# A change to a kernel

A Trainium2 kernel in raw Bass. Each change is traced through the code before it is run; then its result is given, and at the end why.

## The inputs

From the reference program:

~~~python
D_MODEL = 1024
BATCH = 1
SEQ = 512
DEPTH = 1
GRID_W = 64
CTX_LEN = 256
MLA_HEADS = 8
QK_NOPE = 64
QK_ROPE = 32
QK_DIM = QK_NOPE + QK_ROPE
V_DIM = 64
Q_LORA = 384
KV_LORA = 256
ROPE_THETA = 10000.0
Q_BLOCK = 128
F_GROUPS = 4
F_GROUP_DIM = 128
D_F = F_GROUPS * F_GROUP_DIM
OFF_Q = 0
OFF_KV = OFF_Q + Q_LORA
OFF_KPE = OFF_KV + KV_LORA
OFF_F = OFF_KPE + QK_ROPE
OFF_GA = OFF_F + D_F
OFF_GB = OFF_GA + D_MODEL
N_IN = OFF_GB + D_MODEL
N_EXPERTS = 16
D_EXPERT = 512
CAPACITY_FACTOR = 2
EPS = 1e-6
LRU_HEADS = 16
LRU_HEAD_DIM = 64
D_LRU = LRU_HEADS * LRU_HEAD_DIM
SC_GROUPS = 8
SC_GROUP_DIM = 64
D_SC = SC_GROUPS * SC_GROUP_DIM
D_MIX = D_LRU + D_SC
D_IN = 2 * D_LRU + 3 * D_SC
LRU_CONV_WIDTH = 4
SC_CONV_WIDTH = 3
RG_C = 8.0
D_FF = 3 * D_MODEL
FFN_CONV_WIDTH = 3
_drawn_inputs = setup_inputs
def setup_inputs(seed=0):
    out = dict(first_inputs(seed))
    for name, value in second_inputs(seed + 1).items():
        if name != "x":
            out[name + "_2"] = value
    return out
def setup_inputs(seed=0):
    import zlib
    import numpy as np
    out = dict(_drawn_inputs(seed))
    spreads = {}
    factors = {'ctx': 5.746,
     'c_ctx': 4.001,
     'b_mod': 3.425,
     'norm1_g': 8.0,
     'q_a_norm_g': 8.0,
     'kv_a_norm_g': 8.0,
     'w_q_up': 3.367,
     'q_norm_g': 8.0,
     'k_norm_g': 8.0,
     'norm2_g': 7.982,
     'norm1_g_2': 3.651,
     'lru_ba_2': 64.0,
     'lru_bx_2': 64.0,
     'norm2_g_2': 22.408,
     'final_g_2': 7.484,
     'lru_conv_b_2': 8.0}
    for name, (base, spread) in spreads.items():
        noise = np.random.default_rng([zlib.crc32(name.encode()), seed]).standard_normal(out[name].shape)
        drawn = base * np.exp(spread * noise) if base else spread * noise
        out[name] = __import__('jax').numpy.asarray(drawn.astype(out[name].dtype))
    for name, factor in factors.items():
        out[name] = (out[name] * factor).astype(out[name].dtype)
    return out
~~~

## The kernel

This version passes the check below. Parts that the changes do not touch are left out, as marked.

~~~python
import concourse.bass as bass
from concourse import mybir
from contextlib import ExitStack
F32 = mybir.dt.float32
F32R = mybir.dt.float32r
I32 = mybir.dt.int32
ALU = mybir.AluOpType
ACT = mybir.ActivationFunctionType
AX = mybir.AxisListType
P = 128
T = 512
TC = 256
TK = T + TC
D = 1024
KD = D // P
EPS = 1e-6
H = 8
# ... lines 18 to 24 left out
TT = T // P
# ... lines 26 to 29 left out
PAIRS = NE // 2
LRU = 8
SC = 4
FF = 3072 // P
QUARTERS = 4
FQ = FF // QUARTERS
# ... lines 36 to 42 left out
B = 128
# ... lines 44 to 58 left out
        self.at = {}
    def add(self, *name):
        assert name not in self.at, name
        self.at[name] = len(self.at)
# ... lines 63 to 68 left out
        self.tiles = Order()
        self.bank, self.freed, self.prev = [], [], []
# ... lines 71 to 75 left out
    def phase(self, nb):
        self.nb, self.start = nb, len(self.tiles)
# ... lines 78 to 92 left out
    def freed_count(self, t):
        return self.freed[t][1]
def section_start(name, split_only):
    n = 0
    for s, k, split in SECTIONS:
# ... lines 98 to 103 left out
    for _, k, split in SECTIONS:
# ... lines 105 to 110 left out
SPLIT0 = {s: section_start(s, True) for s, _, sp in SECTIONS if sp}
RAW_N = {s: sum(k for _, k, _ in SECTIONS[:i]) for i, (s, _, _) in enumerate(SECTIONS)}
RAW0 = {s: section_start(s, False) for s, _, sp in SECTIONS}
LAST_SPLIT = SPLIT0["w_in_2"]
# ... lines 115 to 119 left out
def blocks(base, first, count, width=B):
    return range(base + first // CH, base + (first + count * width - 1) // CH + 1)
# ... lines 122 to 163 left out
SPLITS = split_steps()
# ... lines 165 to 172 stand in the diff
    for g in range(4):
# ... lines 174 to 249 left out
    def combine(i, j):
# ... lines 251 to 257 left out
    for i in range(PAIRS):
# ... lines 259 to 269 left out
        p.add("act_t", i, by=("act_t_done", i + 1), bank=2)
# ... lines 271 to 295 stand in the diff
    p.phase(5)
    for q in range(QUARTERS):
# ... lines 298 to 303 left out
PLAN = make_plan()
TILE = PLAN.tiles
LAST = PLAN.last_user
NSPLIT = len(RAW_OF_SPLIT)
def split_due(c):
    n = RAW_OF_SPLIT[c] - NRAW
# ... lines 310 to 316 stand in the diff
SPLIT_DUE = [split_due(c) for c in range(NSPLIT)]
FFN0 = TILE["ff_g", 0, 0]
FFN_TILES = 2 * FQ + KD
FFN_CHUNKS = 9
def build(nc, stream, cols_d, x_d, ctx_d, router_d, wab_d, rope_d, rot_d, dftc_d, ident_d, iota_d, out):
    with ExitStack() as ctx:
        base = 16512
        def at(name, kb, shape, dt=F32):
            return nc.alloc_sbuf_tensor_at(name, shape, dt, offset=base + int(kb * 1024))
        def sem(name):
            return ctx.enter_context(nc.semaphore(name))
# ... lines 328 to 331 left out
        R = 80
        x1 = at("x1", R + 96, [P, KD, T])
        cols = at("cols", R + 122.75, [P, NCOLS])
        mod = at("mod", R + 124.25, [P, 48, 2])
# ... lines 336 to 349 left out
        h_hi = at("h_hi", R + 0, [P, KD, T], F32R)
        h_lo = at("h_lo", R + 16, [P, KD, T], F32R)
# ... lines 352 to 401 left out
        m_hi = at("m_hi", R + 0, [P, KD, T], F32R)
# ... lines 403 to 408 stand in the diff
        h2t = at("h2t", R + 56, [P, TT, D])
# ... lines 410 to 418 left out
        slots = at("slots", R + 118, [NE, T])
# ... lines 420 to 425 left out
        aff_m = at("aff_m", R + 122.5625, [P, TT])
# ... lines 427 to 439 stand in the diff
        sc_c = at("sc_c", R + 112, [P, T])
        sc_cx = at("sc_cx", R + 114, [P, T])
        sc_acc = at("sc_acc", R + 116, [P, T])
# ... lines 443 to 458 stand in the diff
        ex_used = sem("ex_used")
# ... lines 460 to 462 left out
        w_lo_done = sem("w_lo_done")
        tile_full = sem("tile_full")
        freed_act = sem("freed_act")
        freed_dve = sem("freed_dve")
        hi_done = sem("hi_done")
        lo_done = sem("lo_done")
# ... lines 469 to 473 left out
        modb_done = sem("modb_done")
# ... lines 475 to 480 left out
        sq_done = sem("sq_done")
        sq_summed = sem("sq_summed")
        pre_done = sem("pre_done")
# ... lines 484 to 490 left out
        resid_done = sem("resid_done")
# ... lines 492 to 494 left out
        bc_full = sem("bc_full")
# ... lines 496 to 504 left out
        silu_e = sem("silu_e")
        act_done = sem("act_done")
        act_t_done = sem("act_t_done")
        conv_done = sem("conv_done")
        a_sq_done = sem("a_sq_done")
# ... lines 510 to 517 left out
        sp_done = sem("sp_done")
# ... lines 519 to 528 stand in the diff
        def bank(*name):
            return psum[:, PLAN.bank[TILE[name]], :]
        def full(eng, *name):
            eng.wait_ge(tile_full, TILE[name] + 1)
        @block.sync
        def _(sp):
# ... lines 535 to 547 left out
            def refill(n):
                split, k = CHUNKS[n - NRAW]
# ... lines 550 to 562 left out
                    sp.wait_ge(tile_full, LAST["split", LAST_SPLIT - NHL + (m - NRAW) // 2] + 1)
# ... lines 564 to 573 left out
        def _(pool):
            nc.gpsimd.memset(ones[:], 1.0).then_inc(ones_done, 1)
            def lo(c, slot, raw_slot):
# ... lines 577 to 582 stand in the diff
                for t in range(TT):
# ... lines 584 to 610 left out
            def modulation_b():
# ... lines 612 to 614 left out
                def chunk(i, c):
                    slot = (n + c) % NRAW
                    pool.wait_ge(raw_full[slot], i * 16 + 16 * ((n + c) // NRAW + 1))
                    for m in range(2):
                        w = raw[:, slot, m * KD * B:(m + 1) * KD * B].rearrange("p (k c) -> p k c", k=KD)
                        ins = nc.gpsimd.tensor_tensor(w, w, x_cond, ALU.mult)
# ... lines 621 to 641 left out
        def _(pe):
            mm = nc.tensor.matmul
            seen = [0]
            def open_tile(*name):
                t = TILE[name]
                prev = PLAN.prev[t]
                if prev is not None:
                    pe.wait_ge(freeing[PLAN.freed[prev][0]], PLAN.freed_count(prev))
                return psum[:, PLAN.bank[t], :]
            def weights(base, off, width):
                c, o = base + off // CH, off % CH
                assert o + width <= CH
                if c + 1 > seen[0]:
                    pe.wait_ge(w_lo_done, c + 1)
                    seen[0] = c + 1
                return w_hi[:, c % NHL, o:o + width], w_lo[:, c % NHL, o:o + width]
            def mm3(o, w, x, start, stop):
                mm(o, w[0], x[0], start=start, stop=False)
                mm(o, w[0], x[1], start=False, stop=False)
                return mm(o, w[1], x[0], start=False, stop=stop)
            def done(ins):
                ins.then_inc(tile_full, 1)
            def project(o, base, off, width, ks, x_of):
                for i, k in enumerate(ks):
                    last = mm3(o, weights(base, off + i * width, width), x_of(k), i == 0, i == len(ks) - 1)
                return last
# ... lines 668 to 671 left out
                o = open_tile("mod", g)
# ... lines 673 to 691 left out
            def columns(o, at, src, tiles, rows=P, start=True, stop=True):
                for t in range(tiles):
                    last = mm(o[:, at + t:at + t + 1], src[:, t * P:(t + 1) * P], one[0:rows, :],
                              start=start and t == 0, stop=stop, skip_group_check=True)
                return last
            def broadcast(o, at, tiles, rows=P):
                for t in range(tiles):
                    last = mm(o[0:rows, t * P:(t + 1) * P], rcol[:, at + t:at + t + 1].to_broadcast([P, rows]), ident[:],
                              start=True, stop=True)
                return last
            rcols = [0]
            def wait_rcol():
                rcols[0] += 1
                pe.wait_ge(rcol_done, rcols[0])
# ... lines 706 to 715 left out
            o, o2 = open_tile("bc_x"), open_tile("bc_c")
            wait_rcol()
            done(broadcast(o, 0, TT))
            done(broadcast(o2, TT, 2))
# ... lines 720 to 732 stand in the diff
# ... lines 733 to 735 left out
            pe.wait_ge(lo_done, SPLITS["hc", KD - 1] + 1)
# ... lines 737 to 869 left out
            project_two((open_tile("attn_o", 0), open_tile("attn_o", 1)),
                        lambda i, k: weights(SPLIT0["wo"], (i * 4 + k) * B, B), att_x, SPLITS["attn", 0], 4)
# ... lines 872 to 884 stand in the diff
                        lambda i, k: weights(SPLIT0["w_out"], (i * 8 + k) * B, B), merged_x, SPLITS["m", 0])
# ... lines 886 to 893 stand in the diff
# ... lines 894 to 927 left out
                o = open_tile("gates", i)
# ... lines 929 to 938 left out
                o = open_tile("combine", i, j)
# ... lines 940 to 961 left out
            for i in range(PAIRS):
# ... lines 963 to 967 left out
                o = open_tile("gate_e", i)
# ... lines 969 to 993 left out
                for half in range(2):
                    o = open_tile("ye", i, half)
                    for c in range(2):
                        last = two_blocks(o, a_of, m0 + 8 + 2 * half + c, 2 * c, FE)
# ... lines 998 to 1006 stand in the diff
                    o = open_tile(name, j)
# ... lines 1008 to 1048 stand in the diff
                    if c + 1 > got[0]:
                        pe.wait_ge(w_lo_done, q * FFN_CHUNKS + ffc + c + 1)
                        got[0] = c + 1
# ... lines 1052 to 1058 stand in the diff
                        bank_free(q, t + 1)
                        for k in range(FQ):
                            pe.wait_ge(lo_done, q * FQ + SPLITS["ff", 0, k] + 1)
# ... lines 1062 to 1069 left out
                    bank_free(q, t)
# ... lines 1071 to 1088 stand in the diff
            nsplit = [0]
            def split_weights(t):
# ... lines 1091 to 1100 left out
            def take(*name):
                split_weights(TILE[name])
                full(act, *name)
                return bank(*name)
            def hi(dst, src, **kw):
                A(dst, src, ACT.Identity if "bias" in kw else ACT.Copy, **kw).then_inc(hi_done, 1)
            pres = [0]
            def hi_of_pre(dst, src, **kw):
                pres[0] += 1
                act.wait_ge(pre_done, pres[0])
                hi(dst, src, **kw)
# ... lines 1112 to 1210 left out
            for j in range(KD):
                split_weights(TILE["attn_o", j])
                if j >= 1:
# ... lines 1214 to 1228 stand in the diff
            for j in range(KD):
                act.wait_ge(h2_pre, j + 1)
                A(h2[:, j, :], h2[:, j, :], ACT.Identity, bias=mod[:, 3 * KD + j, 0:1]).then_inc(h2_done, 1)
# ... lines 1232 to 1248 left out
            for i in range(PAIRS):
# ... lines 1250 to 1252 left out
                A(gate_s[:], bank("gate_e", i), ACT.Silu).then_inc(silu_e, 1)
# ... lines 1254 to 1268 stand in the diff
                    act.wait_ge(lru_b_done, j)
                A(e_i[:], take("lru_i", j), ACT.Sigmoid, bias=col("lru_bx_2", j)).then_inc(freed_act, 1)
                act.wait_ge(freed_act, PLAN.freed_count(TILE["lru_r", j]))
                A(lru_v[:, j, :], lru_a[:, j, :], ACT.Tanh, scale=c8[:, j:j + 1]).then_inc(av_done, 1)
            def lru_decay():
                for j in range(LRU):
                    A(lru_a[:, j, :], lru_a[:, j, :], ACT.Exp, scale=nc8[:, j:j + 1]).then_inc(act_seq, 1)
# ... lines 1276 to 1282 stand in the diff
            act.wait_ge(sp_done, 1)
# ... lines 1284 to 1302 stand in the diff
                hi(ysc_hi[:, j, :], sc_y[:])
# ... lines 1304 to 1324 stand in the diff
            assert pres[0] == pf
            for q in range(QUARTERS):
# ... lines 1327 to 1333 stand in the diff
                        A(acc[:, g % 2, :], o, ACT.Copy, scale=wcol).then_inc(acc_done, 1)
                    act.wait_ge(accg_done, g + 1)
                    A(ff_gl[:, g % 2, :], acc_g[:, g % 2, :], ACT.Gelu_apprx_tanh).then_inc(glu_done, 1)
                    act.wait_ge(pre_done, pf + g + 1)
                    if i == 0 and q >= 1:
                        full(act, "ff_o", q - 1, KD - 1)
# ... lines 1340 to 1346 stand in the diff
        @block.vector
        def _(dve):
            V = nc.vector
            n = [0]
            def link(ins):
                n[0] += 1
                ins.then_inc(dve_seq, 1)
                dve.wait_ge(dve_seq, n[0])
            def pre_(ins):
                ins.then_inc(pre_done, 1)
            def lo(dst, src, hi_part, *name):
                dve.wait_ge(hi_done, SPLITS[name] + 1)
                return V.tensor_tensor(dst, src, hi_part.bitcast(F32), ALU.subtract)
            def take(*name):
                full(dve, *name)
                return bank(*name)
            def free(ins):
                ins.then_inc(freed_dve, 1)
# ... lines 1365 to 1367 left out
                free(V.tensor_tensor(mod[:, 4 * g:4 * g + 4, :], take("mod", g)[:, 0:8].rearrange("p (m c) -> p m c", c=2),
                                     b, ALU.add))
# ... lines 1370 to 1393 left out
            def modulation_x(c):
                dve.wait_ge(raw_full[c % NRAW], 16 * (c // NRAW + 1))
                for k in range(KD):
# ... lines 1397 to 1399 left out
                    else:
                        ins = V.scalar_tensor_tensor(out=macc_x[:, c, :], in0=w, scalar=s, in1=macc_x[:, c, :],
# ... lines 1402 to 1421 left out
            def norm(count, pre_of, mk_pre, mk_lo):
                for j in range(count + 1):
                    if j < count:
                        pre_(mk_pre(j))
                    if j >= 1:
                        mk_lo(j - 1).then_inc(lo_done, 1)
            def mk0(src, a, r, w):
                def f(j):
                    if j >= 2:
                        dve.wait_ge(lo_done, SPLITS[w, j - 2] + 1)
                    elif w == "hc":
                        dve.wait_ge(lo_done, SPLITS["h", KD - 2 + j] + 1)
                    return V.scalar_tensor_tensor(out=pre[:, j % 2, 0:src.shape[2]], in0=src[:, j, :], scalar=a[:, j:j + 1],
                                                  in1=r, op0=ALU.mult, op1=ALU.mult)
                return f
            def lo0(dst, hi_t, i, w, width):
                def f(j):
                    dve.wait_ge(hi_done, SPLITS[w, j] + 1)
                    return V.scalar_tensor_tensor(out=dst[:, j, :], in0=pre[:, j % 2, 0:width], scalar=mod[:, j, i:i + 1],
                                                  in1=hi_t[:, j, :].bitcast(F32), op0=ALU.add, op1=ALU.subtract)
# ... lines 1442 to 1555 left out
            def residual(j, name, base, scale=None):
                o = take(*name)
                if scale is None:
                    ins = V.tensor_tensor(x1[:, j, :], o, x1[:, j, :], ALU.add)
                else:
                    ins = V.scalar_tensor_tensor(out=x1[:, j, :], in0=o, scalar=scale, in1=x1[:, j, :],
                                                 op0=ALU.mult, op1=ALU.add)
                ins.then_inc(resid_done, 1)
            nrms = [0]
            def inverse():
# ... lines 1566 to 1577 stand in the diff
            lg = take("logits")[:, 0:TT * NE].rearrange("p (t e) -> p t e", t=TT)
            link(V.tensor_reduce(aff_m[:], lg, AX.X, ALU.max))
            V.tensor_tensor(aff[:], lg, aff_m[:].unsqueeze(2).to_broadcast([P, TT, NE]), ALU.subtract).then_inc(logit_max, 1)
# ... lines 1581 to 1604 left out
            def combined(i, j):
                residual(j, ("combine", i, j), 0, mod[:, 5 * KD + j, 0:1])
# ... lines 1607 to 1617 left out
            for i in range(PAIRS):
# ... lines 1619 to 1637 left out
                for half in range(2):
                    dve.wait_ge(hi_done, SPLITS["ye", i, half] + 1)
                    w = slice(half * T, half * T + T)
# ... lines 1641 to 1661 stand in the diff
# ... lines 1662 to 1669 left out
# ... lines 1670 to 1677 stand in the diff
                u = conv_u[:, j % 3, :]
                tap = lambda k: col("lru_conv_w_2", k * LRU + j)
# ... lines 1680 to 1684 left out
                V.scalar_tensor_tensor(out=u[:, 3:T], in0=o[:, 0:T - 3], scalar=tap(0), in1=u[:, 3:T],
                                       op0=ALU.mult, op1=ALU.add).then_inc(conv_done, 1)
            def lru_gates(j):
                dve.wait_ge(freed_act, PLAN.freed_count(TILE["lru_i", j]))
# ... lines 1689 to 1706 stand in the diff
                link(V.tensor_scalar(sc_acc[:], sc_cx[:], tap(2), None, ALU.mult))
                for k in (1, 0):
# ... lines 1709 to 1714 stand in the diff
                dve.wait_ge(lo_done, SPLITS["y_sc", j] + 1)
# ... lines 1716 to 1718 left out
            for j in range(LRU):
                dve.wait_ge(mult_done, j + 1)
                link(V.tensor_tensor(lru_b[:, j, :], lru_b[:, j, :], lru_v[:, j, :], ALU.mult))
# ... lines 1722 to 1739 stand in the diff
                    if i < FQ:
                        g = q * FQ + i
# ... lines 1742 to 1747 stand in the diff
# ... lines 1748 to 1757 left out
                    if i >= 1:
                        g = q * FQ + i - 1
# ... lines 1760 to 1766 stand in the diff
def kernel(**inputs):
# ... lines 1768 to 1772 left out
    def tiles(w, m=B):
# ... lines 1774 to 1784 left out
    norm = 1.0 / np.sqrt(T * P)
# ... lines 1786 to 1804 left out
    mod = tiles(w_mod)
# ... lines 1806 to 1828 left out
    w2 = a["w_in_2"][0]
# ... lines 1830 to 1879 left out
~~~

## The check

Each version is built for the chip and then run in the instruction-level simulator with its race detector on. The run must end, and the outputs must be finite and agree with the reference within bounds. A version can fail by a data race, a semaphore race, a deadlock, NaN or inf, wrong values, a read of memory that it has not written, or a refusal by the build. The simulator fills memory that was never written with NaN and refuses most reads of bytes that still belong to an earlier tile. The race detector takes semaphore waits and drains, with what follows from them, as order. Queue order serves between TensorE's matmuls and transposes, except in the row-tile case below; on another engine it does not order a compute instruction's write after an earlier compute instruction's read, whatever the distance. It also counts as data races, when nothing orders them, two engines on one PSUM bank and 32-partition quadrant, reads included; two matmuls from different row tiles of one tiling mode into one bank and quadrant; and two Pool instructions in which different Q7 cores both read or both write the same 16 partitions, the cores being counted from each operand's start partition. A wait on an engine's compute instruction covers its earlier compute instructions. Most reads of SBUF or PSUM bytes last written under another tensor's name are refused, padding included.

## Change 1, to the kernel above

~~~diff
--- before.py
+++ after.py
@@ -165,8 +165,10 @@
 GROUPS = PAIRS // 2
 RES2 = 2 * KD + PAIRS * KD
 PRE_Q = 2 * KD + QL + KL
-PRE_SC = PRE_Q + 2 * H + 2 * KD
-PRE_FF = PRE_SC + SC + LRU + KD
+PRE_SC = PRE_Q + 2 * H + KD
+PRE_FF = PRE_SC + SC + LRU
+GATES_AFTER = {3: (0,), 4: (1, 2), 5: (3,), 6: (4,), 7: (5,)}
+GATES_LAST = (6, 7)
 def make_plan():
     p = Plan()
     s1 = SPLIT0["s1"]
@@ -271,25 +273,29 @@
         xe(i, 1)
         for half in range(2):
             p.add("ye", i, half, by=("lo_done", SPLITS["ye", i, half] + 1), bank=3 + half)
-    p.phase(6)
     for j in range(KD):
-        p.add("combine", PAIRS - 1, j, by=("resid_done", RES2 - KD + j + 1))
+        p.add("combine", PAIRS - 1, j, by=("resid_done", RES2 - KD + j + 1), bank=(0, 1, 2, 5)[j % 4])
     w = SPLIT0["w_in_2"]
+    def lru_gates(i):
+        p.add("lru_r", i, by="act")
+        p.add("lru_i", i, by="act")
     for j in range(LRU):
-        p.add("lru_x", j, by=("conv_done", j + 1), split=blocks(w, j * 8 * B, 8))
-        if j >= 2:
-            p.add("lru_r", j - 2, by="act")
-            p.add("lru_i", j - 2, by="act")
+        if j == 2:
+            p.phase(6)
+        p.add("lru_x", j, by=("conv_done", j + 1), split=blocks(w, j * 8 * B, 8), bank=3 + j if j < 2 else None)
+        for i in GATES_AFTER.get(j, ()):
+            lru_gates(i)
     for j in range(SC):
-        p.add("sc_c", j, by="act", split=blocks(w, (LRU + 3 * j) * 8 * B, 8))
+        p.add("sc_c", j, split=blocks(w, (LRU + 3 * j) * 8 * B, 8))
         if j == 0:
-            for i in (LRU - 2, LRU - 1):
-                p.add("lru_r", i, by="act")
-                p.add("lru_i", i, by="act")
+            for i in GATES_LAST:
+                lru_gates(i)
         p.add("sc_x", j, split=blocks(w, (LRU + 3 * j + 1) * 8 * B, 8))
         p.add("sc_b", j, by=("pre_done", PRE_SC + j + 1), split=blocks(w, (LRU + 3 * j + 2) * 8 * B, 8))
     for j in range(LRU):
-        p.add("lru_gate", j, by="act", split=blocks(w, (LRU + 3 * SC + j) * 8 * B, 8))
+        p.add("lru_gate", j, by=("gl_in", j + 1), split=blocks(w, (LRU + 3 * SC + j) * 8 * B, 8))
+    p.phase(6)
+    p.start -= 4
     for j in range(KD):
         p.add("mix_o", j, by=("resid_done", RES2 + j + 1), split=blocks(SPLIT0["w_out_2"], j * 12 * B, 12))
     w = SPLIT0["ffn"]
@@ -310,7 +316,7 @@
     due = [LAST["split", c - NHL] + 1] if c >= NHL else [0]
     due += [LAST["raw", k] + 1 for sp, k in CHUNKS[:max(n + 1, 0)] if not sp]
     if c >= SPLIT0["w_in_2"]:
-        due.append(TILE["ye", PAIRS - 1, 1] + 1)
+        due.append(TILE["gate_e", PAIRS - 1] + 1)
     if SPLIT0["wo"] <= c < SPLIT0["w_in_2"]:
         due.append(TILE["sT", H - 1, 3 if c == SPLIT0["wo"] else 5])
     return max(due)
@@ -403,6 +409,7 @@
         m_lo = at("m_lo", R + 16, [P, KD, T], F32R)
         m_tmp = at("m_tmp", R + 42, [P, 2, T])
         sq = at("sq", R + 48, [P, 2, T])
+        sq_2 = at("sq_2", R + 48, [P, 4, T])
         h2 = at("h2", R + 80, [P, KD, T])
         h2t_hi = at("h2t_hi", R + 16, [P, TT, D], F32R)
         h2t_lo = at("h2t_lo", R + 32, [P, TT, D], F32R)
@@ -427,13 +434,15 @@
         aff_s = at("aff_s", R + 122.59375, [P, TT])
         top8 = at("top8", R + 122.625, [NE, 8])
         affs = at("affs", R + 116, [P, TT, 2 * NE], F32R)
-        lru_a = at("lru_a", R + 32, [P, LRU, T])
+        lru_a = at("lru_a", R + 0, [P, LRU, T])
         lru_v = at("lru_v", R + 48, [P, LRU, T])
         lru_b = at("lru_b", R + 64, [P, LRU, T])
-        g_pre = at("g_pre", R + 80, [P, 2, T])
+        b_hi = at("b_hi", R + 16, [P, KD, T], F32R)
+        b_lo = at("b_lo", R + 32, [P, KD, T], F32R)
         conv_u = at("conv_u", R + 84, [P, 3, T])
         e_i = at("e_i", R + 90, [P, T])
-        a_sq = at("a_sq", R + 118, [P, 2, T])
+        a_sq = [at("a_sq0", R + 118, [P, T]), at("a_sq1", R + 90, [P, T])]
+        rstd_s = at("rstd_s", R + 120, [P, T])
         wab = at("wab", R + 112, [P, 2, LRU, P])
         ysc_hi = at("ysc_hi", R + 80, [P, SC, T], F32R)
         ysc_lo = at("ysc_lo", R + 88, [P, SC, T], F32R)
@@ -443,16 +452,16 @@
         sc_y = at("sc_y", R + 94, [P, T])
         gl = at("gl", R + 112, [P, 2, T])
         y_pre = at("y_pre", R + 116, [P, 2, T])
-        ylru_hi = at("ylru_hi", R + 32, [P, LRU, T], F32R)
+        ylru_hi = at("ylru_hi", R + 0, [P, LRU, T], F32R)
         ylru_lo = at("ylru_lo", R + 64, [P, LRU, T], F32R)
-        ff_hi = at("ff_hi", R + 32, [P, FQ, T], F32R)
-        ff_lo = at("ff_lo", R + 44, [P, FQ, T], F32R)
-        acc_g = at("acc_g", R + 56, [P, 2, T])
-        acc_u = at("acc_u", R + 60, [P, 2, T])
-        ff_gl = at("ff_gl", R + 64, [P, 2, T])
-        ff_pre = at("ff_pre", R + 68, [P, 2, T])
-        sq_last = at("sq_last", R + 72, [P, 2, T])
-        y_out = at("y_out", R + 0, [P, KD, T])
+        ff_hi = at("ff_hi", R + 48, [P, FQ, T], F32R)
+        ff_lo = at("ff_lo", R + 60, [P, FQ, T], F32R)
+        acc_g = at("acc_g", R + 0, [P, 2, T])
+        acc_u = at("acc_u", R + 4, [P, 2, T])
+        ff_gl = at("ff_gl", R + 8, [P, 2, T])
+        ff_pre = at("ff_pre", R + 12, [P, 2, T])
+        sq_last = at("sq_last", R + 80, [P, 4, T])
+        y_out = at("y_out", R + 16, [P, KD, T])
         psum = nc.alloc_psum_tensor("psum", [P, 8, T], F32)
         raw_full = [sem(f"raw_full{i}") for i in range(NRAW)]
         ex_full = [sem(f"ex_full{i}") for i in range(NEX)]
@@ -519,10 +528,14 @@
         y_done = sem("y_done")
         out_done = sem("out_done")
         z_done = sem("z_done")
+        gl_in = sem("gl_in")
+        gl_done = sem("gl_done")
+        ffz_done = sem("ffz_done")
         freeing = {"act": freed_act, "dve": freed_dve, "lo_done": lo_done, "resid_done": resid_done,
                    "qk_raw": qk_raw, "logit_max": logit_max, "act_done": act_done, "conv_done": conv_done,
                    "pre_done": pre_done, "accg_done": accg_done, "accu_done": accu_done,
-                   "modb_done": modb_done, "silu_e": silu_e, "act_t_done": act_t_done}
+                   "modb_done": modb_done, "silu_e": silu_e, "act_t_done": act_t_done,
+                   "gl_in": gl_in}
         block = ctx.enter_context(nc.Block())
         def col(name, j=0, n=1):
             return cols[:, COLS[name] + j:COLS[name] + j + n]
@@ -577,6 +590,8 @@
                 pool.wait_ge(w_hi_done, c + 1)
                 if LAST_SPLIT <= c < LAST_SPLIT + NHL:
                     pool.wait_ge(ex_used, PAIRS * EX_CHUNKS - NEX + NRAW + 2 * (c - LAST_SPLIT) + 2)
+                if c == LAST_SPLIT + 2:
+                    pool.wait_ge(lo_done, SPLITS["g", KD - 1] + 1)
                 nc.gpsimd.tensor_tensor(w_lo[:, slot, :], raw[:, raw_slot, :], w_hi[:, slot, :].bitcast(F32),
                                         ALU.subtract).then_inc(w_lo_done, 1)
             def token_lo():
@@ -720,13 +735,15 @@
             s1 = SPLIT0["s1"]
             hx = lambda k: (h_hi[:, k, :], h_lo[:, k, :])
             hcx = lambda k: (hc_hi[:, k, :], hc_lo[:, k, :])
-            def project_two(o2, w_of, x_of, splits, tiles=KD):
+            def project_two(o2, w_of, x_of, splits, tiles=KD, behind=None):
                 for k in range(tiles):
                     pe.wait_ge(lo_done, (splits + k if isinstance(splits, int) else splits[k]) + 1)
                     for i in range(2):
                         last = mm3(o2[i], w_of(i, k), x_of(k), k == 0, k == tiles - 1)
                         if k == tiles - 1:
                             done(last)
+                    if behind is not None:
+                        behind(k)
             ks = range(KD)
             project_two((open_tile("cq", 0), open_tile("cq", 1)),
                         lambda i, k: weights(s1, S1_QKV + (i * KD + k) * B, B), hx, SPLITS["h", 0])
@@ -872,13 +889,13 @@
             for j in range(2, KD):
                 done(project(open_tile("attn_o", j), SPLIT0["wo"], j * 4 * B, B, range(4), att_x))
             nsums = [0]
-            def sum_squares(j, buf, first, last_one):
+            def sum_squares(j, buf, slots=2):
                 nsums[0] += 1
                 pe.wait_ge(sq_done, SQ0 + nsums[0])
-                columns(psum[:, 7, :], 0, buf[:, j % 2, :], TT, start=first, stop=last_one).then_inc(sq_summed, 1)
-                if last_one:
-                    wait_rcol()
-                    broadcast(psum[:, 6, :], 0, TT).then_inc(bc_full, 1)
+                columns(psum[:, 7, :], 0, buf[:, j % slots, :], TT, start=j == 0, stop=j == KD - 1).then_inc(sq_summed, 1)
+            def rstd_rows():
+                wait_rcol()
+                broadcast(psum[:, 6, :], 0, TT).then_inc(bc_full, 1)
             SQ0 = 2 + QL + 2 * KL
             merged_x = lambda k: (m_hi[:, k, :], m_lo[:, k, :])
             project_two((open_tile("merged", 0), open_tile("merged", 1)),
@@ -886,8 +903,9 @@
             for j in range(1, KD):
                 if j >= 2:
                     done(project(open_tile("merged", j), SPLIT0["w_out"], j * 8 * B, B, ks, merged_x))
-                sum_squares(j - 1, sq, j == 1, False)
-            sum_squares(KD - 1, sq, False, True)
+                sum_squares(j - 1, sq)
+            sum_squares(KD - 1, sq)
+            rstd_rows()
             o = open_tile("logits")
             for k in range(KD):
                 pe.wait_ge(h2_done, k + 1)
@@ -998,9 +1016,6 @@
                     done(last)
             for j in range(KD):
                 combine(PAIRS - 1, j, first=j == 0)
-                if j >= 1:
-                    sum_squares(j - 1, sq, j == 1, False)
-            sum_squares(KD - 1, sq, False, True)
             w2 = SPLIT0["w_in_2"]
             def gates(j):
                 for g, name in enumerate(("lru_r", "lru_i")):
@@ -1008,41 +1023,50 @@
                     if g == 0:
                         pe.wait_ge(conv_done, j + 1)
                     done(mm(o, wab[:, g, j, :], conv_u[:, j % 3, :], start=True, stop=True))
+            bx = lambda k: (b_hi[:, k, :], b_lo[:, k, :])
+            def sums_behind(k):
+                if k >= 1:
+                    sum_squares(k - 1, sq_2, 4)
             project_two((open_tile("lru_x", 0), open_tile("lru_x", 1)),
-                        lambda i, k: weights(w2, (i * KD + k) * B, B), hx, SPLITS["g", 0])
+                        lambda i, k: weights(w2, (i * KD + k) * B, B), bx, SPLITS["g", 0], behind=sums_behind)
+            sum_squares(KD - 1, sq_2, 4)
             for j in range(2, LRU):
-                done(project(open_tile("lru_x", j), w2, j * 8 * B, B, ks, hx))
+                done(project(open_tile("lru_x", j), w2, j * 8 * B, B, ks, bx))
                 if j == 2:
+                    rstd_rows()
+                if j == 3:
                     pe.wait_ge(wab_in, 16)
-                gates(j - 2)
+                for i in GATES_AFTER.get(j, ()):
+                    gates(i)
             for j in range(SC):
                 for i, name in enumerate(("sc_c", "sc_x", "sc_b")):
-                    done(project(open_tile(name, j), w2, (LRU + 3 * j + i) * 8 * B, B, ks, hx))
+                    done(project(open_tile(name, j), w2, (LRU + 3 * j + i) * 8 * B, B, ks, bx))
                     if i == 0 and j == 0:
-                        gates(LRU - 2)
-                        gates(LRU - 1)
+                        for g in GATES_LAST:
+                            gates(g)
             for j in range(LRU):
-                done(project(open_tile("lru_gate", j), w2, (LRU + 3 * SC + j) * 8 * B, B, ks, hx))
+                done(project(open_tile("lru_gate", j), w2, (LRU + 3 * SC + j) * 8 * B, B, ks, bx))
             mix_x = lambda k: (ysc_hi[:, k, :], ysc_lo[:, k, :]) if k < SC else \
                 (ylru_hi[:, k - SC, :], ylru_lo[:, k - SC, :])
             project_two((open_tile("mix_o", 0), open_tile("mix_o", 1)),
                         lambda i, k: weights(SPLIT0["w_out_2"], (i * 12 + k) * B, B), mix_x,
                         [SPLITS["y_sc", k] if k < SC else SPLITS["y_lru", k - SC] for k in range(SC + LRU)], SC + LRU)
-            for j in range(1, KD):
-                if j >= 2:
-                    done(project(open_tile("mix_o", j), SPLIT0["w_out_2"], j * 12 * B, B, range(12), mix_x))
-                sum_squares(j - 1, sq, j == 1, False)
-            sum_squares(KD - 1, sq, False, True)
+            for j in range(2, KD):
+                done(project(open_tile("mix_o", j), SPLIT0["w_out_2"], j * 12 * B, B, range(12), mix_x))
+                sum_squares(j - 2, sq_2, 4)
             ffc = SPLIT0["ffn"]
             def bank_free(q, t):
                 t -= 5
-                if t < 0:
+                if t < 0 and isinstance(q, int) and q == 0:
+                    prev = PLAN.prev[FFN0 + t + 5]
+                    pe.wait_ge(freeing[PLAN.freed[prev][0]], PLAN.freed_count(prev))
+                elif t < 0:
                     pe.wait_ge(resid_done, q * KD + RES2 + t + KD + 1)
                 elif t < 2 * FQ:
                     pe.wait_ge((accg_done, accu_done)[t % 2], q * FQ + t // 2 + 1)
                 else:
                     pe.wait_ge(resid_done, q * KD + RES2 + KD + t - 2 * FQ + 1)
-            def quarter(q):
+            def quarter(q, behind=lambda t: None):
                 got = [0]
                 def ww(off):
                     c, o = off // CH, off % CH
@@ -1052,7 +1076,8 @@
                     return w_hi[:, (ffc + c) % NHL, o:o + B], w_lo[:, (ffc + c) % NHL, o:o + B]
                 bank_free(q, 0)
                 bank_free(q, 1)
-                project_two((psum[:, 0, :], psum[:, 1, :]), lambda i, k: ww((i * KD + k) * B), hx, SPLITS["g2", 0])
+                project_two((psum[:, 0, :], psum[:, 1, :]), lambda i, k: ww((i * KD + k) * B), bx, SPLITS["g2", 0])
+                behind(1)
                 for t in range(2, FFN_TILES):
                     if t == 2 * FQ:
                         bank_free(q, t)
@@ -1071,18 +1096,30 @@
                     o = psum[:, t % 5, :]
                     if t < 2 * FQ:
                         for k in range(KD):
-                            last = mm3(o, ww((t * KD + k) * B), hx(k), k == 0, k == KD - 1)
+                            last = mm3(o, ww((t * KD + k) * B), bx(k), k == 0, k == KD - 1)
                     else:
                         j = t - 2 * FQ
                         for k in range(FQ):
                             last = mm3(o, ww((2 * FQ * KD + j * FQ + k) * B), (ff_hi[:, k, :], ff_lo[:, k, :]),
                                        k == 0, k == FQ - 1)
                     done(last)
-            with pe.Fori(0, QUARTERS - 1) as q:
+                    behind(t)
+            def norm_behind(t):
+                if t == 1:
+                    sum_squares(KD - 2, sq_2, 4)
+                    sum_squares(KD - 1, sq_2, 4)
+                if t == 2:
+                    rstd_rows()
+            def last_behind(t):
+                if t >= 2 * FQ + 2:
+                    sum_squares(t - 2 * FQ - 2, sq_last, 4)
+            quarter(0, norm_behind)
+            with pe.Fori(1, QUARTERS - 1) as q:
                 quarter(q)
-            quarter(QUARTERS - 1)
-            for j in range(KD):
-                sum_squares(j, sq_last, j == 0, j == KD - 1)
+            quarter(QUARTERS - 1, last_behind)
+            sum_squares(KD - 2, sq_last, 4)
+            sum_squares(KD - 1, sq_last, 4)
+            rstd_rows()
         @block.scalar
         def _(act):
             A = nc.scalar.activation
@@ -1214,15 +1251,17 @@
                     hi_of_pre(m_hi[:, j - 1, :], m_tmp[:, (j - 1) % 2, :])
             hi_of_pre(m_hi[:, KD - 1, :], m_tmp[:, (KD - 1) % 2, :])
             nsq = [0]
-            def residual_squares(names, buf, base):
+            def residual_squares(names, buf, base, slots=2, part=None):
                 for j in range(KD):
                     if names is not None:
                         split_weights(TILE[names + (j,)])
                     act.wait_ge(resid_done, base + j + 1)
-                    if nsq[0] >= 2:
-                        act.wait_ge(sq_summed, nsq[0] - 1)
+                    if part is not None:
+                        hi(b_hi[:, j, :], x1[:, j, :], scale=col(part, j))
+                    if j >= slots:
+                        act.wait_ge(sq_summed, nsq[0] - slots + 1)
                     nsq[0] += 1
-                    A(buf[:, j % 2, :], x1[:, j, :], ACT.Square).then_inc(sq_done, 1)
+                    A(buf[:, j % slots, :], x1[:, j, :], ACT.Square).then_inc(sq_done, 1)
                 if names is not None:
                     split_weights(TILE[names + (KD - 1,)] + 1)
             residual_squares(("merged",), sq, KD)
@@ -1254,15 +1293,14 @@
                 if i // 2 + 1 < GROUPS:
                     dispatched(i // 2 + 1, i % 2 * 2)
                     dispatched(i // 2 + 1, i % 2 * 2 + 1)
+                if i == PAIRS - 1:
+                    split_weights(TILE["ye", i, 0])
                 act.wait_ge(freed_dve, PLAN.freed_count(TILE["gates", i]))
                 for half in range(2):
                     full(act, "ye", i, half)
                     hi(ye_hi[:, i % 2, half * T:half * T + T], bank("ye", i, half), scale=gcol[:, i:i + 1])
-            split_weights(TILE["combine", PAIRS - 1, 0])
             act.dma_start(wab[:], wab_d).then_inc(wab_in, 16)
-            residual_squares(("combine", PAIRS - 1), sq, RES2 - KD)
-            for j in range(KD):
-                hi_of_pre(h_hi[:, j, :], g_pre[:, j % 2, :])
+            residual_squares(("combine", PAIRS - 1), sq_2, RES2 - KD, 4, "norm1_g_2")
             def lru_gates(j):
                 A(lru_a[:, j, :], take("lru_r", j), ACT.Sigmoid, bias=col("lru_ba_2", j)).then_inc(freed_act, 1)
                 if j >= 1:
@@ -1276,7 +1314,7 @@
                     act.wait_ge(act_seq, 4 + j + 1)
                     if j >= 2:
                         act.wait_ge(v_ready, j - 1)
-                    A(a_sq[:, j % 2, :], lru_a[:, j, :], ACT.Square).then_inc(a_sq_done, 1)
+                    A(a_sq[j % 2][:], lru_a[:, j, :], ACT.Square).then_inc(a_sq_done, 1)
                 act.wait_ge(v_ready, LRU)
                 for j in range(LRU):
                     A(lru_v[:, j, :], lru_v[:, j, :], ACT.Sqrt).then_inc(mult_done, 1)
@@ -1284,19 +1322,13 @@
             A(sp_z, sp_z, ACT.Exp, scale=-1.0).then_inc(act_seq, 1)
             for j in range(LRU):
                 split_weights(TILE["lru_x", j])
-                if j >= 2:
-                    lru_gates(j - 2)
+                for i in GATES_AFTER.get(j, ()):
+                    lru_gates(i)
             for j in range(SC):
-                o = take("sc_c", j)
-                if j >= 1:
-                    full(act, "sc_x", j - 1)
-                    act.wait_ge(freed_dve, PLAN.freed_count(TILE["sc_x", j - 1]))
-                else:
-                    full(act, "lru_i", LRU - 1)
-                A(sc_c[:], o, ACT.Copy).then_inc(freed_act, 1)
+                split_weights(TILE["sc_c", j])
                 if j == 0:
-                    lru_gates(LRU - 2)
-                    lru_gates(LRU - 1)
+                    for i in GATES_LAST:
+                        lru_gates(i)
                 split_weights(TILE["sc_x", j])
                 split_weights(TILE["sc_b", j])
                 act.wait_ge(pre_done, PRE_SC + j + 1)
@@ -1304,21 +1336,16 @@
                 if j == 0:
                     lru_decay()
             for j in range(LRU):
-                o = take("lru_gate", j)
-                if j >= 2:
-                    act.wait_ge(pre_done, PRE_SC + SC + j - 1)
-                else:
-                    act.wait_ge(lo_done, SPLITS["y_sc", SC - 1] + 1)
-                A(gl[:, j % 2, :], o, ACT.Gelu_apprx_tanh).then_inc(freed_act, 1)
+                split_weights(TILE["lru_gate", j])
+                act.wait_ge(gl_in, j + 1)
+                A(gl[:, j % 2, :], gl[:, j % 2, :], ACT.Gelu_apprx_tanh).then_inc(gl_done, 1)
                 if j >= 1:
                     act.wait_ge(pre_done, PRE_SC + SC + j)
                     hi(ylru_hi[:, j - 1, :], y_pre[:, (j - 1) % 2, :])
             act.wait_ge(pre_done, PRE_SC + SC + LRU)
             hi(ylru_hi[:, LRU - 1, :], y_pre[:, (LRU - 1) % 2, :])
             pres[0] = PRE_SC + SC + LRU
-            residual_squares(("mix_o",), sq, RES2)
-            for j in range(KD):
-                hi_of_pre(h_hi[:, j, :], ff_pre[:, j % 2, :])
+            residual_squares(("mix_o",), sq_2, RES2, 4, "norm2_g_2")
             nc.scalar.preload_act_table(ACT.Gelu_apprx_tanh)
             cw = COLS["ffn_conv_w_2"]
             pf = PRE_FF
@@ -1327,7 +1354,9 @@
                 for i in range(FQ):
                     g = q * FQ + i
                     for half, name, acc in ((0, "ff_g", acc_g), (1, "ff_u", acc_u)):
-                        o = take(name, q, i)
+                        split_weights(TILE[name, q, i])
+                        o = bank(name, q, i)
+                        act.wait_ge(ffz_done, 2 * g + half + 1)
                         wcol = cols[:, cw + half * 3 * FF + 2 * FF + g:cw + half * 3 * FF + 2 * FF + g + 1]
                         if g >= 2:
                             act.wait_ge(pre_done, pf + g - 1)
@@ -1340,7 +1369,7 @@
                     hi(ff_hi[:, i, :], ff_pre[:, g % 2, :])
                 for j in range(KD):
                     split_weights(TILE["ff_o", q, j])
-            residual_squares(None, sq_last, RES2 + 4 * KD)
+            residual_squares(None, sq_last, RES2 + 4 * KD, 4)
             for j in range(KD):
                 act.wait_ge(y_done, 1 + j)
                 act.dma_start(out[:, j, :], y_out[:, j, :]).then_inc(out_done, 16)
@@ -1566,12 +1595,27 @@
                 nrms[0] += 1
                 dve.wait_ge(sq_summed, nrms[0] * KD)
                 inverse_norms(psum[:, 7, :], TT, [(0, TT, 1.0 / D)], None)
+            def rstd_rows():
                 dve.wait_ge(bc_full, nrms[0])
                 return psum[:, 6, :]
+            def rstd_kept():
+                link(V.tensor_copy(rstd_s[:], rstd_rows()))
+                return rstd_s[:]
+            def residual_parts(name, base, gain, part, scale_of):
+                for j in range(KD + 1):
+                    if j < KD:
+                        residual(j, name + (j,), base, scale_of(j))
+                    if j >= 1:
+                        k = j - 1
+                        dve.wait_ge(hi_done, SPLITS[part, k] + 1)
+                        V.scalar_tensor_tensor(out=b_lo[:, k, :], in0=x1[:, k, :], scalar=col(gain, k),
+                                               in1=b_hi[:, k, :].bitcast(F32), op0=ALU.mult, op1=ALU.subtract)\
+                            .then_inc(lo_done, 1)
             dve.wait_ge(x_again, 16)
             for j in range(KD):
                 residual(j, ("merged", j), KD, mod[:, 2 * KD + j, 0:1])
-            rstd = inverse()
+            inverse()
+            rstd = rstd_rows()
             for j in range(KD):
                 V.scalar_tensor_tensor(out=h2[:, j, :], in0=x1[:, j, :], scalar=a2[:, j:j + 1], in1=rstd,
                                        op0=ALU.mult, op1=ALU.mult).then_inc(h2_pre, 1)
@@ -1641,21 +1685,11 @@
                     V.scalar_tensor_tensor(out=ye_lo[:, i % 2, w], in0=bank("ye", i, half), scalar=gcol[:, i:i + 1],
                                            in1=ye_hi[:, i % 2, w].bitcast(F32), op0=ALU.mult, op1=ALU.subtract)\
                         .then_inc(lo_done, 1)
-            for j in range(KD):
-                combined(PAIRS - 1, j)
             lam = col("lru_lambda_2", 0, LRU)
             link(V.tensor_scalar(sp_s, lam, -1.0, None, ALU.mult))
             V.tensor_tensor(sp_z, lam, sp_s, ALU.max).then_inc(sp_done, 1)
-            rstd = inverse()
-            def gain(src, dst, g, name):
-                def f(j):
-                    if j >= 2:
-                        dve.wait_ge(lo_done, SPLITS[name, j - 2] + 1)
-                    return V.scalar_tensor_tensor(out=dst[:, j % 2, :], in0=src[:, j, :], scalar=col(g, j), in1=rstd,
-                                                  op0=ALU.mult, op1=ALU.mult)
-                return f
-            norm(KD, None, gain(x1, g_pre, "norm1_g_2", "g"),
-                 lambda j: lo(h_lo[:, j, :], g_pre[:, j % 2, :], h_hi[:, j, :], "g", j))
+            residual_parts(("combine", PAIRS - 1), RES2 - KD, "norm1_g_2", "g", lambda j: mod[:, 5 * KD + j, 0:1])
+            inverse()
             dve.wait_ge(act_seq, 4)
             link(V.tensor_scalar(sp_s2, sp_z, 2.0, None, ALU.add))
             link(V.reciprocal(sp_s2, sp_s2))
@@ -1670,8 +1704,10 @@
             link(V.scalar_tensor_tensor(out=sp_p, in0=sp_p, scalar=2.0, in1=sp_s, op0=ALU.mult, op1=ALU.add))
             link(V.tensor_scalar(c8, sp_p, 8.0, None, ALU.mult))
             link(V.tensor_scalar(nc8, sp_p, -8.0, None, ALU.mult))
+            rstd = rstd_kept()
             def lru_conv(j):
                 o = take("lru_x", j)
+                link(V.tensor_tensor(o, o, rstd, ALU.mult))
                 if j >= 3:
                     full(dve, "lru_i", j - 3)
                     dve.wait_ge(lru_b_done, j - 2)
@@ -1689,18 +1725,22 @@
                 V.tensor_tensor(lru_b[:, j, :], e_i[:], conv_u[:, j % 3, :], ALU.mult).then_inc(lru_b_done, 1)
             def lru_decay(j):
                 dve.wait_ge(a_sq_done, j + 1)
-                V.scalar_tensor_tensor(out=lru_v[:, j, :], in0=a_sq[:, j % 2, :], scalar=1.0, in1=lru_v[:, j, :],
+                V.scalar_tensor_tensor(out=lru_v[:, j, :], in0=a_sq[j % 2][:], scalar=1.0, in1=lru_v[:, j, :],
                                        op0=ALU.add, op1=ALU.mult).then_inc(v_ready, 1)
             for j in range(LRU):
+                if j >= 3:
+                    lru_gates(j - 3)
                 lru_conv(j)
-                if j >= 2:
-                    lru_gates(j - 2)
             for j in range(SC):
+                o = take("sc_c", j)
                 if j == 0:
-                    lru_gates(LRU - 2)
-                    lru_gates(LRU - 1)
+                    for i in range(LRU - 3, LRU):
+                        lru_gates(i)
+                    full(dve, "lru_i", LRU - 1)
+                link(V.tensor_tensor(o, o, rstd, ALU.mult))
+                free(V.tensor_tensor(sc_c[:], o, rstd, ALU.mult))
+                dve.wait_ge(freed_dve, PLAN.freed_count(TILE["sc_c", j]))
                 o = take("sc_x", j)
-                dve.wait_ge(freed_act, PLAN.freed_count(TILE["sc_c", j]))
                 free(V.tensor_tensor(sc_cx[:], o, sc_c[:], ALU.mult))
                 dve.wait_ge(freed_dve, PLAN.freed_count(TILE["sc_x", j]))
                 tap = lambda k: col("sc_conv_w_2", k * SC + j)
@@ -1709,6 +1749,7 @@
                     s = 2 - k
                     link(V.scalar_tensor_tensor(out=sc_acc[:, s:T], in0=sc_cx[:, 0:T - s], scalar=tap(k),
                                                 in1=sc_acc[:, s:T], op0=ALU.mult, op1=ALU.add))
+                link(V.tensor_tensor(sc_acc[:], sc_acc[:], rstd, ALU.mult))
                 o = take("sc_b", j)
                 pre_(V.tensor_tensor(sc_y[:], o, sc_acc[:], ALU.mult))
                 lo(ysc_lo[:, j, :], sc_y[:], ysc_hi[:, j, :], "y_sc", j).then_inc(lo_done, 1)
@@ -1722,18 +1763,18 @@
                 link(V.tensor_tensor_scan(lru_v[:, j, :], lru_a[:, j, :], lru_b[:, j, :], 0.0, ALU.mult, ALU.add))
             for j in range(LRU + 1):
                 if j < LRU:
-                    dve.wait_ge(freed_act, PLAN.freed_count(TILE["lru_gate", j]))
-                    if j >= 2:
-                        dve.wait_ge(lo_done, SPLITS["y_lru", j - 2] + 1)
-                    pre_(V.tensor_tensor(y_pre[:, j % 2, :], lru_v[:, j, :], gl[:, j % 2, :], ALU.mult))
+                    o = take("lru_gate", j)
+                    V.tensor_tensor(gl[:, j % 2, :], o, rstd, ALU.mult).then_inc(gl_in, 1)
                 if j >= 1:
-                    lo(ylru_lo[:, j - 1, :], y_pre[:, (j - 1) % 2, :], ylru_hi[:, j - 1, :], "y_lru", j - 1)\
-                        .then_inc(lo_done, 1)
-            for j in range(KD):
-                residual(j, ("mix_o", j), RES2)
-            rstd = inverse()
-            norm(KD, None, gain(x1, ff_pre, "norm2_g_2", "g2"),
-                 lambda j: lo(h_lo[:, j, :], ff_pre[:, j % 2, :], h_hi[:, j, :], "g2", j))
+                    k = j - 1
+                    dve.wait_ge(gl_done, k + 1)
+                    if k >= 2:
+                        dve.wait_ge(lo_done, SPLITS["y_lru", k - 2] + 1)
+                    pre_(V.tensor_tensor(y_pre[:, k % 2, :], lru_v[:, k, :], gl[:, k % 2, :], ALU.mult))
+                    lo(ylru_lo[:, k, :], y_pre[:, k % 2, :], ylru_hi[:, k, :], "y_lru", k).then_inc(lo_done, 1)
+            residual_parts(("mix_o",), RES2, "norm2_g_2", "g2", lambda j: None)
+            inverse()
+            rstd = rstd_kept()
             cw = COLS["ffn_conv_w_2"]
             for q in range(QUARTERS):
                 for i in range(FQ + 1):
@@ -1742,6 +1783,7 @@
                         for half, name, acc in ((0, "ff_g", acc_g), (1, "ff_u", acc_u)):
                             tap = lambda k: cols[:, cw + half * 3 * FF + k * FF + g:cw + half * 3 * FF + k * FF + g + 1]
                             o = take(name, q, i)
+                            V.tensor_tensor(o, o, rstd, ALU.mult).then_inc(ffz_done, 1)
                             dve.wait_ge(acc_done, 2 * g + half + 1)
                             a = acc[:, g % 2, :]
                             link(V.scalar_tensor_tensor(out=a[:, 1:T], in0=o[:, 0:T - 1], scalar=tap(1), in1=a[:, 1:T],
@@ -1760,7 +1802,8 @@
                         lo(ff_lo[:, i - 1, :], ff_pre[:, g % 2, :], ff_hi[:, i - 1, :], "ff", q, i - 1).then_inc(lo_done, 1)
                 for j in range(KD):
                     residual(j, ("ff_o", q, j), RES2 + (1 + q) * KD)
-            rstd = inverse()
+            inverse()
+            rstd = rstd_rows()
             for j in range(KD):
                 V.scalar_tensor_tensor(out=y_out[:, j, :], in0=x1[:, j, :], scalar=col("final_g_2", j), in1=rstd,
                                        op0=ALU.mult, op1=ALU.mult).then_inc(y_done, 1)
~~~

### Trace

1. The hunks, in order.
   - PRE_SC and PRE_FF shrink. GATES_AFTER and GATES_LAST are new.
   - Plan: last combine gets banks 0, 1, 2, 5. lru_x 0/1 get banks 3, 4, with phase(6) from lru_x 2. sc_c is freed by DVE, lru_gate by `gl_in`. mix_o gets a phase with `p.start -= 4`.
   - `split_due` for w_in_2 moves to gate_e.
   - Buffers: sq_2, b_hi, b_lo, rstd_s and split a_sq are new; lru_a, ylru_hi, acc_*, ff_*, sq_last and y_out move.
   - Semaphores `gl_in`, `gl_done`, `ffz_done` are new. Pool waits at chunk LAST_SPLIT+2.
   - PE: `behind` hooks, new `sum_squares`, `rstd_rows`, bx operands, `Fori(1, ...)`.
   - ACT: b_hi from x1 times gain, in-place Gelu, ffz waits.
   - DVE: `residual_parts`, rstd applied to projection outputs.

2. Pre counts. The g norm (KD) and the g2 norm (KD) no longer increment `pre_done`. PRE_SC loses one KD. PRE_FF loses one more, since its own `+ KD` is dropped. `pres[0]` is set to PRE_SC+SC+LRU, equal to `pf`, so the assertion holds.

3. Banks after the last ye. lru_x 0/1 take banks 3/4, where the last ye tiles were. From lru_x 2 in phase 6: x2=0, x3=1, r0=2, i0=3, x4=4, r1=5, i1=0, r2=1, i2=2, x5=3, r3=4, i3=5, x6=0, r4=1, i4=2, x7=3, r5=4, i5=5, sc_c0=0, r6=1, i6=2, r7=3, i7=4, sc_x0=5, sc_b0=0. The phase holds 6+16+12+8=42 tiles, so lru_gate 6/7 sit in 4/5. With start four back, mix_o 0..7 take 4,5,0,1,2,3,4,5. Banks 6 and 7 stay with the broadcast and sums.

4. Does the new gate order deadlock? r2 (bank 1) needs conv_done 4. DVE runs `lru_gates(0)` before conv 3, and that needs only i0, which PE has issued. x7 (bank 3) needs conv_done 6, and conv 5 needs gates 2, already issued after x4. r7 (bank 3) needs conv_done 8, and conv 7 needs gates 4, issued after x6. ACT's e_i rewrite for gates 6 needs lru_b_done 6, which DVE gives in `range(LRU - 3, LRU)` after `take("sc_c", 0)`, a tile PE issues before gates 6. conv_u slot j%3 is rewritten after `full(dve, "lru_i", j - 3)` and lru_b_done j-2. No cycle.

5. Is rstd available before conv 0? DVE blocks in `rstd_kept()` on `bc_full`. PE issues `rstd_rows()` after x2. x2 opens bank 0, freed by combine 4's residual, and needs no conv. Sums 0..6 run behind k=1..7 and sum 7 follows, so `sq_summed` reaches its KD multiple. ACT's square 7 needs four sums (0..3); PE makes sum 3 at k=4, needing only lo g 4. ACT issues hi before the slot wait, so this closes.

6. Pool's wait. An FFN quarter takes (12·8+8·6)=144 blocks over 9 chunks, so CH=2048. Blocks for lru_x 0/1 are chunk 0 alone. `lo_done` for g 7 needs combines and ACT hi, neither needing split chunk LAST_SPLIT+2. FFN slots `(ffc + c) % NHL` ignore q, so NHL divides 9, giving NHL=3 as the natural value. ACT's early splits are then chunks +0..+2. None reuses the raw slot of +2, whose lo is the one held. No cycle.

7. Early w_hi splits. `due.append(TILE["gate_e", PAIRS - 1] + 1)` lets ACT write w_hi before the ye tiles are full. Pool's `ex_used` threshold shows that expert chunks share this weight space. Does ACT wait for the expert reader too? The body of `split_weights` (1091 to 1100) and the ex slots are left out, so no fault is shown. If it waits on `ex_used`, PE can finish ye 0/1 first: their banks are freed by the previous pair's lo, which does not need the ACT hi now delayed. This remains an open risk.

8. b_hi (R+16..32) and b_lo (R+32..48) are written while later combines run. The printed occupants h2t_hi and h2t_lo feed dispatch, before the last ye. The ye_hi/ye_lo addresses are left out. b_lo j reads x1[j] after hi_done, and ACT's hi waited for `resid_done`, so the DVE read after write is ordered. The second writing of b_hi follows mix_o 0's residual, after PE finished all lru_gate tiles. ylru_hi (0..16), ylru_lo (64..80) and ysc (80..96) are disjoint from b and still readable by mix_o.

9. sq_2 (R+48..56) against lru_v (48..64). ACT's first lru_v write needs lru_r 0, after all eight sums on PE. For mix_o, squares start after a residual, which follows every y_pre on DVE. ff_hi (48..60) overwrites sq_2 only after pre_done, which follows inverse and thus all sums. Each user reads under its own name.

10. a_sq1 at R+90 equals e_i and ysc_lo[:,1]. e_i: ACT enters lru_decay after pre_done PRE_SC+1, which follows DVE's last lru_gates. ysc_lo 1: ACT waits `v_ready, LRU` inside lru_decay before it makes ysc_hi 1, and DVE's lo 1 waits for that hi, so every a_sq read is over. a_sq0 at 118 overlaps wab (112..120). ACT has taken lru_i 7, so PE is done with wab. sc_c at 112 is guarded by `full(dve, "lru_i", LRU - 1)`.

11. rstd_s (120..122) lies in the old a_sq bytes, clear of wab (ends 120), y_pre (116..120) and cols (122.75). It is written by a linked copy before use. Its second write follows gl_done and linked reads.

12. In-place PSUM products. `V.tensor_tensor(o, o, rstd, ALU.mult)` has one PSUM input and an fp32 output, legal by the Trainium skill's PSUM page. For lru_x and sc_c a link follows. In FFN, ACT waits `ffz_done` 2g+half+1 and DVE reads o again only after acc_done, which implies the product landed and ACT left the bank. The ff_u product is in another bank.

13. Values. sc_c = o·rstd², times sc_x, gives both norms before the conv; sc_acc·rstd supplies sc_b's. lru_x and lru_gate get one factor each. The gain is in b. These equal the old normalized products.

14. gl pipeline. DVE at j writes gl_in j+1, then handles k=j-1. ACT's hi k follows Gelu k+1=j, whose gl_in is already given. gl[j%2] is rewritten after y_pre j-2, proved complete by the hi wait in that iteration. sc_c and sc_cx reads are over through the freed_dve waits and links. At j=LRU the final ACT hi closes it.

15. FFN banks. For q=0, tiles 0..4 use `PLAN.prev` and wait for mix_o 2..6. For q=1, t=0 waits RES2+8-5+8+1=RES2+12, which is ff_o 3 of quarter 0, bank (12+3)%5=0. Right. Sums 6/7 run at behind(1) and the broadcast after tile 2, before any accg wait at t=5. In the last quarter, t=14..19 sum squares 0..5, then 6 and 7. sq_last with four slots waits one sum per reuse. y_out (16..32) is written after inverse, past the b readers.

16. acc_g, acc_u, ff_gl and ff_pre (0..16) lie on ylru_hi. ACT writes after ffz_done, which follows all mix_o residuals, so PE's reads are finished. ff_lo over ylru_lo is later still.

17. Weighing: no printed line shows a fault. The riskiest new access is ACT's early w_hi split over space shared with the experts; its closing line is not printed, though Pool's matching `ex_used` wait suggests the scheme covers it. Among printed accesses the riskiest is a_sq1 over ysc_lo, closed by `act.wait_ge(v_ready, LRU)`. The forecast is a pass, with a data race as the main alternative.

Verdict before the run: it passes the check (chance of passing: 72 in 100).

### Result

The version passed the check. It also gave the right result on a Trainium2 chip.

## Why change 1 passed

A near version failed with a data race:

~~~text
PsumBankConflict: PSUM bank conflict (core 0): PE WRITE(psum) and the earlier DVE READ(psum) both use PSUM bank 0, partitions 0-31, and nothing orders them: the earlier instruction is DVE instruction #866 and engine PE is only synchronized with DVE instructions through #864.
Prior Instruction I-10639 : DVE TensorTensor wait:S[tile_full]>=481 out=[dt.float32@x1_53_set+3072:[[4096, 128], [1, 512]]] in=[dt.float32@psum_set:[[4096, 128], [1, 512]], dt.float32@x1_53_set+3072:[[4096, 128], [1, 512]]] op=AluOpType.add  update:S[resid_done]++1
[cut]
~~~

From that version to this one:

~~~diff
--- before.py
+++ after.py
@@ -295,4 +295,6 @@
     for j in range(LRU):
         p.add("lru_gate", j, by=("gl_in", j + 1), split=blocks(w, (LRU + 3 * SC + j) * 8 * B, 8))
+    p.phase(6)
+    p.start -= 4
     for j in range(KD):
         p.add("mix_o", j, by=("resid_done", RES2 + j + 1), split=blocks(SPLIT0["w_out_2"], j * 12 * B, 12))
@@ -1056,5 +1058,8 @@
             def bank_free(q, t):
                 t -= 5
-                if t < 0:
+                if t < 0 and isinstance(q, int) and q == 0:
+                    prev = PLAN.prev[FFN0 + t + 5]
+                    pe.wait_ge(freeing[PLAN.freed[prev][0]], PLAN.freed_count(prev))
+                elif t < 0:
                     pe.wait_ge(resid_done, q * KD + RES2 + t + KD + 1)
                 elif t < 2 * FQ:
~~~

The risky place is FFN tile 0 in bank 0. The phase opened at `lru_x` 2 holds 6+16+12+8=42 tiles, a multiple of 6. Without the new lines, `mix_o` 0 and 6 take bank 0. The old wait for q=0, t=0 is RES2-5+8+1=RES2+4, only `mix_o` 3. PE's last sum before the FFN, `sum_squares(5)`, follows residual 5.

The message fits: offset 3072=6·512 is residual 6 (#866). DVE issues residual 5, lo 4, residual 6, so #864 is residual 5. The unscaled add is a `mix_o` or `ff_o` residual, and `ff_o` 6 sits in bank 18%5=3, so the reader is `mix_o` 6. PE's next write to bank 0 after that tile is FFN tile 0.

`p.phase(6)` and `p.start -= 4` put `mix_o` 0..7 in 4,5,0,1,2,3,4,5, so bank 0 last held `mix_o` 2. The `PLAN.prev` wait names that tile, RES2+3. The old counts would also cover this placement (`mix_o` 3+t against 2+t), so the placement removes the fault; each edit alone is not run. The kernel before the change was protected by `sum_squares(KD - 1, sq, False, True)` ahead of the FFN and the wait for the h split.

The deciding rule, that two engines on one bank and quadrant must be ordered, comes from the message and the Trainium skill's PSUM page.

The trace in hindsight. Steps 3 and 15 decided it: the 42-tile count, `mix_o` in 4,5,0,1,2,3,4,5, and "tiles 0..4 use `PLAN.prev` and wait for mix_o 2..6". Recounted, RES2+12 is `ff_o` 3 of quarter 0, in bank 15%5=0, as stated. Step 6 guessed NHL=3 and the raw slots; step 7 rested on the left-out `split_weights` body; step 8 lacked the `ye_hi` addresses. For the simulator the pass settles these, step 7's doubt included; the chip run gave the right result. Step 17 ranked that doubt and `a_sq1` above the bank handover at the FFN, where the near version failed.

To carry over. When a change moves a reduction's last sums behind the next stage's first tiles, recompute which tile last held each PSUM bank and check that the remaining waits cover its reader, because the moved sums may have been the ordering.
